# A change to a kernel

A Trainium2 kernel in raw Bass. Each change is traced through the code before it is run; then its result is given, and at the end why.

## The inputs

From the reference program:

~~~python
D_MODEL = 1024
BATCH = 1
SEQ = 512
DEPTH = 2
N_A_LAYERS = DEPTH // 2
N_B_LAYERS = DEPTH - N_A_LAYERS
D_FF = 2816
RWKV_HEAD = 64
RWKV_HEADS = D_MODEL // RWKV_HEAD
LORA_DECAY = 64
LORA_AAA = 64
LORA_GATE = 160
RWKV_LN_EPS = 64e-5
N_SHIFT_MIX = 6
DIFF_HEAD = 64
DIFF_HEADS = D_MODEL // (2 * DIFF_HEAD)
DIFF_V_HEAD = 2 * DIFF_HEAD
Q_BLOCK = 128
NORM_EPS = 1e-6
SUBLN_EPS = 1e-5
DEPTH_2 = 1
GRID_W = 64
CTX_LEN = 256
MLA_HEADS = 8
MLA_NOPE = 64
MLA_ROPE = 32
MLA_V = 64
Q_LORA = 256
KV_LORA = 128
MLA_WIDTH = MLA_HEADS * MLA_V
NA_HEADS = 8
NA_DIM = 64
NA_KR = 8
NA_KC = 16
NA_WIDTH = NA_HEADS * NA_DIM
ROPE_THETA = 10000.0
EPS = 1e-6
KV_SPLITS = (KV_LORA, MLA_ROPE, NA_WIDTH, NA_WIDTH)
Q_SPLITS = (Q_LORA, MLA_WIDTH, NA_WIDTH, NA_WIDTH, D_MODEL, D_MODEL)
KV_COLS = KV_LORA + MLA_ROPE + 2 * NA_WIDTH
IN_WIDTH = KV_COLS + Q_LORA + MLA_WIDTH + 2 * NA_WIDTH + 2 * D_MODEL
_drawn_inputs = setup_inputs
def setup_inputs(seed=0):
    out = dict(first_inputs(seed))
    for name, value in second_inputs(seed + 1).items():
        if name != "x":
            out[name + "_2"] = value
    return out
def setup_inputs(seed=0):
    import zlib
    import numpy as np
    out = dict(_drawn_inputs(seed))
    spreads = {}
    factors = {'ffn_norm': 3.217,
     'mix_norm': 4.511,
     'rwkv_w1': 8.0,
     'rwkv_w2': 8.0,
     'rwkv_a0': 4.823,
     'rwkv_k_k': 64.0,
     'rwkv_k_a': 8.0,
     'rwkv_ln_g': 53.89,
     'rwkv_ln_b': 50.595,
     'kv_norm': 6.767,
     'k_norm': 8.0,
     'diff_q_norm': 8.0,
     'diff_subln': 64.0,
     'ctx_2': 7.004,
     'c_ctx_2': 2.956,
     'b_mod_2': 8.0,
     'norm_g_2': 8.0,
     'g_cq_2': 8.0,
     'w_uq_2': 6.849,
     'g_ckv_2': 8.0,
     'rpb_2': 64.0}
    for name, (base, spread) in spreads.items():
        noise = np.random.default_rng([zlib.crc32(name.encode()), seed]).standard_normal(out[name].shape)
        drawn = base * np.exp(spread * noise) if base else spread * noise
        out[name] = __import__('jax').numpy.asarray(drawn.astype(out[name].dtype))
    for name, factor in factors.items():
        out[name] = (out[name] * factor).astype(out[name].dtype)
    return out
~~~

## The kernel

This version passes the check below. Parts that the changes do not touch are left out, as marked.

~~~python
import math
from contextlib import ExitStack
import numpy as np
import concourse.bass as bass
from concourse import mybir
F32 = mybir.dt.float32
F32R = mybir.dt.float32r
ALU = mybir.AluOpType
ACT = mybir.ActivationFunctionType
AX_X = mybir.AxisListType.X
P = 128
C = 1024
# ... lines 13 to 22 left out
MLA_HEADS, NOPE, ROPE, MLA_V = 8, 64, 32, 64
QK = NOPE + ROPE
# ... lines 25 to 32 left out
MISC_BANK, TURNING = 7, 7
# ... lines 34 to 49 left out
    def at(self, key):
        return self.sem, self.count[key]
    def by(self, key):
        self.made += self.step
        assert self.count[key] == self.made, (key, self.count[key], self.made)
        return self.sem, self.step
    def last(self):
        return self.sem, self.total
class Steps:
    def __init__(self, sem):
        self.sem, self.made = sem, 0
    def by(self):
        self.made += 1
        return self.sem, 1
    def now(self):
        return self.sem, self.made
# ... lines 66 to 80 left out
def program(nc, I, K, out):
    with ExitStack() as ctx:
        def sb(name, shape, dt=F32, on=None):
            return (on or ctx).enter_context(nc.sbuf_tensor(name, shape, dt))
        def signal(name, keys=(), step=1):
            return Signal(ctx.enter_context(nc.semaphore(name)), keys, step)
# ... lines 87 to 117 left out
        span, at = {}, 0
        for n, w in (("ckv", 128), ("kr", 32), ("kb", 512), ("vb", 512), ("cq", 256), ("za", 512),
# ... lines 120 to 150 left out
        layer["cq"] = dense(w_in2, c0=span["cq"][0], c1=span["cq"][1])
        layer["uq"] = dense(w_uq, step=4 * QK)
# ... lines 153 to 169 left out
        jobs, block_jobs, emptied = [], {}, {}
# ... lines 171 to 177 left out
        def add_jobs(stage, bi, by, n, extras=0, paired=False, width=T):
# ... lines 179 to 196 left out
        def add_dense(stage, by, n=None, **kw):
# ... lines 198 to 471 left out
        add_dense("cq", "act")
        for i in range(2):
            squared.expect(("cq", i))
        column_plan("cq")
        operand_plan("cq", 2)
        add_dense("uq", "act", n=4)
        close("uq")
        ATTN_ORDER = woven(MLA_HEADS, 5 * TB, LANES, False)
# ... lines 480 to 533 left out
        rope_in, window_in = signal("rope_in", ("cos", "sin", "swap"), 16), signal("window_in", [0], 16)
# ... lines 535 to 539 left out
        ps = ctx.enter_context(nc.psum_tensor("banks", [P, 8, T], F32))
# ... lines 541 to 547 left out
        attn_sums = {name: sb(f"{name}_sums", [P, MLA_HEADS, TB]) for name in ("mla", "na")}
# ... lines 549 to 633 left out
        with ExitStack() as ph:
            with ExitStack() as ph2:
                mod_tmp = sb("mod_tmp", [P, 3, T], on=ph2)
            o_mla = sb("mla_out", [P, MLA_HEADS // 2, T], on=ph)
            with ExitStack() as ph2:
                ka = sb("mla_keys", [QK, MLA_HEADS, KEYS], on=ph2)
                qa = sb("mla_queries", [QK, MLA_HEADS, T], on=ph2)
                va = sb("mla_values", [P, KEY_TILES, MLA_HEADS * MLA_V], on=ph2)
                with ExitStack() as ph3:
                    cosm = sb("cosines", [QK, T], on=ph3)
                    sinm = sb("sines", [QK, T], on=ph3)
                    small = sb("mla_tmp", [P, 2, T], on=ph3)
                    ckv = sb("ckv_hi", [P, 1, T], F32R, on=ph3), sb("ckv_lo", [P, 1, T], F32R, on=ph3)
                    cckv = sb("cckv_hi", [P, 1, CTX], F32R, on=ph3), sb("cckv_lo", [P, 1, CTX], F32R, on=ph3)
                    cq = sb("cq_hi", [P, 2, T], F32R, on=ph3), sb("cq_lo", [P, 2, T], F32R, on=ph3)
                    swap = sb("swap", [QK, QK], on=ph3)
# ... lines 650 to 665 left out
                gtmp = sb("gated_tmp", [P, 2, T], on=ph2)
        with ExitStack() as ph:
            normed = sb("normed", [P, KC, T], on=ph)
            o_rows = sb("out_rows", [P, TB, C], on=ph)
        f32 = lambda a: a.bitcast(F32)
        joined = lambda a: a.rearrange("p q t -> p (q t)")
        chunks = lambda a: a.rearrange("p (c t) -> p c t", t=CHUNK)
        blocks = lambda a: a.rearrange("p (b t) -> p b t", t=P)
        heads_ = lambda a: a.rearrange("p (q n) -> p q n", n=HEAD)
        two_ident = op[1][:, 2, 0:P]
        LAM_INIT = 0.8 - 0.6 * math.exp(-0.3 * 1)
        def mix_at(n, k):
            if n in ("w1", "r"):
                return rkv[0][:, k]
# ... lines 680 to 685 stand in the diff
                    self.t = [x[:, 4 * lane + i // 2, (i % 2) * HT:(i % 2 + 1) * HT] for i in range(8)]
                    self.ar, self.bt, self.kt = ar_[:, lane], bk_[:, lane, 0], bk_[:, lane, 1]
                    self.av, self.w, self.mq, self.nq = av_[:, lane], blocks(op_raw[:, 0, 4 * lane]), mq_[:, lane], nq_[:, lane]
                    self.bn, self.kn, self.vn = (nat_[:, lane, i] for i in range(3))
                    self.inv, self.inv_t, self.xm, self.mh = (blocks(op[0][:, 4 * lane + i]) for i in range(4))
                    self.ml = blocks(m_lo[:, lane])
                else:
                    first, second = third[:, 0], third[:, 1]
                    paired = lambda a: a.rearrange("p (q a t) -> p q a t", a=2, t=P)
                    self.t = [first[:, i * HT:(i + 1) * HT] for i in range(8)]
                    self.mq, self.nq = paired(first[:, 8 * HT:12 * HT]), paired(second[:, 0:4 * HT])
                    self.ar = paired(second[:, 4 * HT:6 * HT])
                    self.bt, self.kt = second[:, 6 * HT:7 * HT], second[:, 7 * HT:8 * HT]
                    self.av, self.w = blocks(second[:, 8 * HT:10 * HT]), blocks(second[:, 10 * HT:12 * HT])
# ... lines 700 to 706 left out
                                                           self.mq[:, :, 0, :])
                self.sm = stat[:, lane]
                self.last = chunks(self.t[2])[:, :, CHUNK - 1:CHUNK]
        wkv_ready, carry_clear = signal("wkv_constants", [0]), signal("carry_clear", [0])
        rcol_turned, rcol_ready = signal("rstd_turned", [0]), signal("rstd_column_ready", [0])
        lam_sum, lam_dots = signal("lambda_spread", [0]), signal("lambda_dots", ["read", "dots"])
        lam_exp, lam_ready = signal("lambda_exp", [0]), signal("lambda_ready", [0])
        sc_ready = signal("silu_c_ready", [0])
        ctx_turned, ctx_kept = signal("ctx_turned_pe", range(KC)), signal("ctx_kept", range(KC))
        normed_ctx = signal("ctx_normed", range(KC))
        normed_x = signal("x_normed", range(KC))
        mod_ready = signal("mod_ready", [0])
        kr_swapped, kr_sin = signal("rope_key_swapped", [0]), signal("rope_key_sin", [0])
# ... lines 720 to 726 stand in the diff
        def pe_program(pe):
            def fence(stage):
                for sem, value in ends[stage]:
                    pe.wait_ge(sem, value)
            def dense_pass(stage, operand, ready, natural=False, spans=None, extra=None, extra_ready=None, hook=None):
                for bi, ids in enumerate(layer[stage]):
                    width, made = units[ids[0]]["width"], block_jobs[stage, bi]
                    for ui, uid in enumerate(ids):
                        u = units[uid]
                        pe.wait_ge(*weights_lo.at(uid))
                        for j in made:
                            job = jobs[j]
                            c0, m = spans[job["i"]] if spans else (job["i"] * P, P)
# ... lines 740 to 770 left out
            def rms_pass(name, fed, free, tiles=KC, w=T):
                pe.wait_ge(*summed.at((fed, tiles - 1)))
                pe.wait_ge(*free)
                nc.tensor.matmul(ps[:, MISC_BANK, 0:w], ones[:, :], sq_sum[:, 0:w], start=True,
                                 stop=True).then_inc(*rms_sum.by(name))
            def column_sums(name, parts, free):
                c = 0
                pe.wait_ge(*free)
                for sources, w in parts:
                    for tb in range(w // P):
                        for i, src in enumerate(sources):
                            mm = nc.tensor.matmul(ps[:, MISC_BANK, c:c + 1], src[:, tb * P:(tb + 1) * P], ones[:, 0:1],
# ... lines 783 to 785 left out
            def spread(part, c, w=T):
                for tb in range(w // P):
                    mm = nc.tensor.matmul(ps[:, MISC_BANK, tb * P:(tb + 1) * P],
# ... lines 789 to 800 left out
            def head_sums(kind, i, free):
                pe.wait_ge(*head_sq.at((kind, i)))
                pe.wait_ge(*free)
                nc.tensor.matmul(ps[:, MISC_BANK], headsum[:, :], sq[:, i % 2], start=True,
# ... lines 805 to 808 left out
            for i in range(2):
                mm = nc.tensor.transpose(ps[:, MISC_BANK, i * P:(i + 1) * P], packs[:, i], ident[:, :])
# ... lines 811 to 817 left out
                    mm = nc.tensor.transpose(ps[:, jobs[job]["bank"], tb * P:(tb + 1) * P],
                                             x_rows[:, tb, k * P:(k + 1) * P], ident[:, :])
# ... lines 820 to 838 left out
                            mm = nc.tensor.matmul(ps[p0:p0 + c1 - c0, job["bank"]], ring_raw[:, u["ring"], kk, c0:c1],
                                                  mix_at(n, k), start=k == 0, stop=k == KC - 1)
# ... lines 841 to 845 left out
            def between(kind, n, k):
                if kind == "turn":
                    pe.wait_ge(*fill_act.at(("row", n)))
                    for j in range(4):
                        mm = nc.tensor.transpose(ps[:, MISC_BANK, 2 * j:2 * j + 2], row[0:2, j * P:(j + 1) * P], ident[0:2, 0:2])
                    mm.then_inc(*fill_pe.by(("turn", n, 0)))
                elif kind == "mod":
# ... lines 853 to 857 left out
                    mm = nc.tensor.matmul(ps[0:2, MISC_BANK], sc[:, k], ring_raw[:, units[uid]["ring"], k % 2, :],
# ... lines 859 to 861 left out
                else:
# ... lines 863 to 871 left out
                    mm = nc.tensor.matmul(ps[:, MISC_BANK], joined(ring_raw[:, units[uid]["ring"]])[:, k * P:(k + 1) * P],
# ... lines 873 to 884 left out
                def at(event):
                    return m, half, event
# ... lines 887 to 1063 left out
            def first_keys(bi, ui):
                if bi == 0 and ui == 2:
                    rms_pass("kv", "ffn01", rms_root.at("ffn01"))
                    pe.wait_ge(*rms_ready.at("kv"))
                    for tb in range(TB):
                        mm = nc.tensor.matmul(ps[:, MISC_BANK, tb:tb + 1], rstd[0:1, tb * P:(tb + 1) * P], ones[0:1, 0:1],
# ... lines 1070 to 1079 left out
            def first_queries(bi, ui):
                if bi == 0 and ui == 2:
                    rms_pass("q", "ffn10", head_root.at(("k", 7)))
                elif bi == 0 and ui == 3:
                    pe.wait_ge(*lam_in.at(0))
                    pe.wait_ge(*rms_root.at("q"))
                    nc.tensor.matmul(ps[:, MISC_BANK, 0:256], ones[0:1, :], lam[0:1, 0:256], start=True,
# ... lines 1087 to 1091 left out
            def head_columns(i):
# ... lines 1093 to 1095 left out
                for tb in range(TB):
                    c = ((i - HEAD_TAIL) * TB + tb) * 2
                    mm = nc.tensor.matmul(ps[:, MISC_BANK, c:c + 2], sq[:, i % 2, tb * P:(tb + 1) * P],
# ... lines 1099 to 1109 left out
                        mm = nc.tensor.matmul(ps[e * HEAD:(e + 1) * HEAD, jobs[job]["bank"], tb * P:(tb + 1) * P],
                                              head_cols[:, i, tb, e:e + 1].broadcast_to([P, HEAD]), ident[:, :],
                                              start=True, stop=True)
# ... lines 1113 to 1147 left out
            def turn_ctx(bi):
                if 1 <= bi <= 4:
# ... lines 1150 to 1154 left out
                    for k in (2 * bi - 2, 2 * bi - 1):
                        for tb in range(CTX // P):
                            mm = nc.tensor.transpose(ps[:, MISC_BANK, k % 2 * CTX + tb * P:k % 2 * CTX + (tb + 1) * P],
# ... lines 1158 to 1167 left out
            dense_pass("ckv", op, lambda k: op_lo.at(("h", k)), spans=[(0, P), (NOPE, QK)],
# ... lines 1169 to 1174 left out
            pe.wait_ge(*latent_normed.at("ckv"))
# ... lines 1176 to 1178 left out
            pe.wait_ge(*latent_normed.at("cckv"))
            nc.tensor.matmul(ps[0:QK, MISC_BANK], swap[NOPE:QK, :], ka[NOPE:QK, 0, 0:T], start=True,
                             stop=True).then_inc(*kr_swapped.by(0))
            dense_pass("uk", ckv, lambda k: op_lo.at(("ckv", k)), extra=cckv,
                       extra_ready=lambda k: op_lo.at(("cckv", k)))
            dense_pass("uv", ckv, lambda k: op_lo.at(("ckv", k)), natural=True, extra=cckv,
                       extra_ready=lambda k: op_lo.at(("cckv", k)))
            dense_pass("cq", op, lambda k: op_lo.at(("h", k)))
            for i in range(2):
                pe.wait_ge(*squared.at(("cq", i)))
            column_sums("cq", [((sq[:, 0], sq[:, 1]), T)], kr_sin.at(0))
            pe.wait_ge(*rms_inv.at("cq"))
            spread("cq", 0)
            def swaps(bi, ui):
# ... lines 1193 to 1200 stand in the diff
                probs_, turned_ = probs[name]
                for hd, lane, s in ATTN_ORDER:
                    A, B = 2 * lane, 2 * lane + 1
                    flat = ps[:, A:B + 1].rearrange("p a b -> p (a b)")
                    tb, s = divmod(s, 5)
                    if s == 0:
                        if lane % 2 == 0 and tb:
                            pe.wait_ge(*lane_dve[lane].at((name, "o", hd, tb - 1)))
                        elif lane % 2 == 0 and hd >= LANES:
                            pe.wait_ge(*lane_dve[lane].at((name, "o", hd - LANES, TB - 1)))
                        lhs, rhs, rhs_ctx = scores(hd, tb)
                        nc.tensor.matmul(ps[:, A], lhs, rhs, start=True, stop=True)
                        nc.tensor.matmul(ps[:, B, 0:CTX], lhs, rhs_ctx, start=True,
# ... lines 1214 to 1229 left out
            fence("uq")
            pe.wait_ge(*q_done.at(MLA_HEADS - 1))
            pe.wait_ge(*kr_spread.at(0))
            attention("mla", lambda hd, tb: (qa[:, hd, tb * P:(tb + 1) * P], ka[:, hd, 0:T], ka[:, hd, T:KEYS]),
# ... lines 1234 to 1254 left out
                            mm = nc.tensor.matmul(ps[e * HEAD:(e + 1) * HEAD, jobs[job]["bank"], tb * P:(tb + 1) * P],
                                                  attn_sums[name][:, 2 * k + e, tb:tb + 1].broadcast_to([P, HEAD]),
                                                  ident[:, :], start=True, stop=True)
# ... lines 1258 to 1262 left out
            column_sums("final", [((sq_sum,), T)], q_sin.at(MLA_HEADS - 1))
# ... lines 1264 to 1271 left out
                    mm = nc.tensor.transpose(ps[:, jobs[job]["bank"], tb * P:(tb + 1) * P],
                                             normed[:, k, tb * P:(tb + 1) * P], ident[:, :])
                mm.then_inc(*out_turned.by(k))
        def act_program(act):
# ... lines 1276 to 1309 left out
            def root(name, dst, free=None, channels=C, w=T):
# ... lines 1311 to 1313 left out
                nc.scalar.activation(dst, ps[:, MISC_BANK, 0:w], ACT.Sqrt, bias=eps[:, EPS_NORM:EPS_NORM + 1],
                                     scale=1.0 / channels).then_inc(*rms_root.by(name))
            def root_columns(name, n=TB, channels=C):
                act.wait_ge(*rms_sum.at(name))
                nc.scalar.activation(rcols[:, 0:n], ps[:, MISC_BANK, 0:n], ACT.Sqrt, bias=eps[:, EPS_NORM:EPS_NORM + 1],
# ... lines 1319 to 1359 left out
            def head_sqrt(kind, i, free):
# ... lines 1361 to 1363 left out
                nc.scalar.activation(kv_tmp[:, :], ps[:, MISC_BANK], ACT.Sqrt, bias=eps[:, EPS_NORM:EPS_NORM + 1],
# ... lines 1365 to 1401 left out
            for place, (lane, m, half, step) in enumerate(WKV_ORDER):
                for kind, n in FILL_ACT.get(place, ()):
                    act.wait_ge(*fill_pe.at(("mod" if kind == "row" else kind, n, KC - 1)))
                    if kind == "r":
                        if n >= 2:
                            act.wait_ge(*done_in(lane_dve, n - 2, 1, "bonus0"))
                        nc.scalar.activation(op_raw[:, 1, n % 2], ps[:, MISC_BANK], ACT.Copy).then_inc(*fill_act.by(("r", n)))
                    elif kind == "v":
                        nc.scalar.activation(v_[:, n % 2], ps[:, MISC_BANK], ACT.Copy).then_inc(*fill_act.by(("v", n)))
                    else:
                        nc.scalar.activation(row[:, :], ps[0:2, MISC_BANK], ACT.Copy).then_inc(*fill_act.by(("row", n)))
# ... lines 1413 to 1417 left out
                def at(event):
                    return m, half, event
# ... lines 1420 to 1542 left out
            nc.scalar.activation(head_cols.rearrange("p i t e -> p (i t e)"),
                                 ps[:, MISC_BANK, 0:2 * TB * (KC - HEAD_TAIL)], ACT.Sqrt,
# ... lines 1545 to 1601 left out
            square("ckv", 0, small[:, 0], emptied_at(block_jobs["ckv", 0][0]), summed.at(("ffn11", KC - 1)))
            square("ckv", 1, o_mla[:, 2, 0:CTX], emptied_at(block_jobs["ckv", 0][2]), None, w=CTX)
            root_columns("ckv", TB + CTX // P, channels=P)
            put_hi("ckv", 0, ckv[0][:, 0], small[:, 0], latent_normed.at("ckv"), scale=vec("g_ckv_2"))
            put_hi("cckv", 0, cckv[0][:, 0], o_mla[:, 2, 0:CTX], latent_normed.at("cckv"), scale=vec("g_ckv_2"))
# ... lines 1607 to 1620 left out
            convert_all("cq")
            act.wait_ge(*kr_done.at("x"))
            act.wait_ge(*op_lo.at(("cckv", 0)))
            for i, job in enumerate(block_jobs["cq", 0]):
                act.wait_ge(*done_at("cq", 0, i))
                nc.scalar.activation(o_mla[:, i], ps[:, jobs[job]["bank"]], ACT.Copy).then_inc(*evac_a.by(job))
            for i in range(2):
                square("cq", i, o_mla[:, i], emptied_at(block_jobs["cq", 0][i]), rms_sum.at("ckv"))
            root_columns("cq", channels=2 * P)
            for i in range(2):
                put_hi("cq", i, cq[0][:, i], o_mla[:, i], latent_normed.at(("cq", i)), scale=vec("g_cq_2", i))
            for bi, ids in enumerate(layer["uq"]):
                for uid in ids:
                    convert(uid)
                for i, job in enumerate(block_jobs["uq", bi]):
                    act.wait_ge(*done_at("uq", bi, i))
                    nc.scalar.activation(qa[:, 4 * bi + i], ps[0:QK, jobs[job]["bank"]], ACT.Copy).then_inc(*evac_a.by(job))
# ... lines 1638 to 1651 left out
            fence("uq")
            act.wait_ge(*q_done.at(MLA_HEADS - 1))
            attention("mla", QK ** -0.5)
# ... lines 1655 to 1697 left out
            for bi, ids in enumerate(layer["w_out"]):
                for uid in ids:
                    convert(uid)
                for k in range(4 * bi, 4 * bi + 4):
                    square("w_out", k, x[:, k], ready_at("w_out", k), rms_sum.at("cq"))
# ... lines 1703 to 1710 left out
        def dve_program(dve):
# ... lines 1712 to 1731 left out
            def add_square(name, k, free=None, w=T):
# ... lines 1733 to 1737 left out
                else:
                    dve.wait_ge(*summed.at((name, k - 1)))
                    nc.vector.tensor_tensor(sq_sum[:, 0:w], sq_sum[:, 0:w], sq[:, k % 2, 0:w],
                                            ALU.add).then_inc(*summed.by((name, k)))
# ... lines 1742 to 1757 left out
            def ffn(name, rms_name, fed, x_before, new_root=True, side=None):
                for part, (f0, f1) in enumerate(FFN_PARTS):
# ... lines 1760 to 1769 left out
                            nc.vector.tensor_tensor(tmp[:, (2 * bi + i % 2) % 3, i // 2], ps[:, jobs[job]["bank"]],
                                                    rstd[:, :], ALU.mult).then_inc(*evac_d.by(job))
# ... lines 1772 to 1784 left out
                    for bi, ids in enumerate(layer[name, "down", part]):
                        for uid in ids:
                            convert(uid)
                        for i, job in enumerate(block_jobs[(name, "down", part), bi]):
# ... lines 1789 to 1795 left out
                            nc.vector.scalar_tensor_tensor(out=x[:, k], in0=ps[:, jobs[job]["bank"]], scalar=0.5,
                                                           in1=x[:, k], op0=ALU.mult,
                                                           op1=ALU.add).then_inc(*evac_d.by(job))
# ... lines 1799 to 1804 left out
            def head_scale(kind, i, dst, gain_):
                dve.wait_ge(*head_root.at((kind, i)))
                nc.vector.reciprocal(kv_tmp[:, :], kv_tmp[:, :]).then_inc(*dve_own.by())
                dve.wait_ge(*dve_own.now())
# ... lines 1809 to 1812 left out
            nc.vector.tensor_copy(vecs[:, :], ps[:, MISC_BANK, 0:2 * P]).then_inc(*vectors_ready.by(0))
# ... lines 1814 to 1821 left out
                nc.vector.tensor_copy(x[:, k], ps[:, jobs[job]["bank"]]).then_inc(*evac_d.by(job))
# ... lines 1823 to 1828 left out
            nc.vector.memset(h[:, :, 0:1], 0.0).then_inc(*dve_own.by())
            dve.wait_ge(*rms_spread.at("mix"))
            def mix(n, which, k):
                if n == "k":
                    dve.wait_ge(*ready_at(("ffn00", "down", 1), k))
                    nc.vector.scalar_tensor_tensor(out=h[:, k, 1:T + 1], in0=x[:, k], scalar=vec("mix_norm", k),
                                                   in1=ps[:, MISC_BANK], op0=ALU.mult, op1=ALU.mult).then_inc(*dve_own.by())
                    dve.wait_ge(*dve_own.now())
                    nc.vector.tensor_tensor(dx[:, k], h[:, k, 0:T], h[:, k, 1:T + 1],
                                            ALU.subtract).then_inc(*dve_own.by())
                    dve.wait_ge(*dve_own.now())
# ... lines 1840 to 1845 left out
                nc.vector.scalar_tensor_tensor(out=mix_at(n, k), in0=dx[:, k], scalar=vec("rwkv_mu", which * KC + k),
                                               in1=h[:, k, 1:T + 1], op0=ALU.mult,
                                               op1=ALU.add).then_inc(*mixed_made.by((n, k)))
# ... lines 1849 to 1873 left out
            for place, (lane, m, half, step) in enumerate(WKV_ORDER):
                for kind, i in FILL_DVE.get(place, ()):
                    n = 4 * i
                    dve.wait_ge(*fill_pe.at(("turn", i, 0)))
                    nc.vector.tensor_tensor(mod[:, n:n + 4, :], ps[:, MISC_BANK, 0:8].rearrange("p (i j) -> p i j", j=2),
                                            vecs[:, nb + n:nb + n + 4].unsqueeze(2).broadcast_to([P, 4, 2]),
                                            ALU.add).then_inc(*fill_dve.by(("mod", i)))
# ... lines 1881 to 1886 left out
                def at(event):
                    return m, half, event
# ... lines 1889 to 1897 left out
                elif step == "decay":
# ... lines 1899 to 1901 left out
                    nc.vector.tensor_tensor_scan(L.t[1], run[:, :], lw_t, 0.0, ALU.mult,
                                                 ALU.add).then_inc(*by_dve.by(at("cs")))
# ... lines 1904 to 1911 left out
                elif step == "keys":
                    dve.wait_ge(*done_in(lane_act, m, 0, "a"))
                    nc.vector.tensor_scalar(L.t[4], a_t, -1.0, vec("rwkv_k_a", m), ALU.add,
                                            ALU.mult).then_inc(*by_dve.by(at("am")))
                    dve.wait_ge(*by_dve.at(at("am")))
                    nc.vector.scalar_tensor_tensor(out=L.t[4], in0=L.t[4], scalar=1.0, in1=L.k, op0=ALU.add,
# ... lines 1918 to 1953 left out
                elif step == "refine":
                    dve.wait_ge(*by_pe.at(at("rx")))
                    nc.vector.scalar_tensor_tensor(out=L.xm, in0=blocks(ps[:, bank("rx")]), scalar=-1.0,
                                                   in1=f32(two_ident).unsqueeze(1).broadcast_to([P, 4, P]), op0=ALU.mult,
                                                   op1=ALU.add).then_inc(*by_dve.by(at("rx")))
# ... lines 1959 to 1964 left out
                elif step == "gh":
# ... lines 1966 to 1969 left out
                    for j in range(2):
                        dve.wait_ge(*by_pe.at(at(f"gh{j}")))
                        for e in range(2):
# ... lines 1973 to 1976 left out
                            nc.vector.tensor_tensor(gv, pv[:, 0], gv, ALU.add)
                            last = nc.vector.tensor_copy(hv, pv[:, 1])
                        last.then_inc(*by_dve.by(at(f"gh{j}")))
                elif step == "z":
                    dve.wait_ge(*by_pe.at(at("z")))
                    nc.vector.tensor_tensor(blocks(L.t[3]), blocks(ps[:, bank("z"), 0:HT]), L.ar[:, :, 1, :],
                                            ALU.add).then_inc(*by_dve.by(at("z")))
# ... lines 1984 to 1986 left out
                elif step[0] == "s":
# ... lines 1988 to 1992 left out
                    nc.vector.tensor_tensor(dst, ps[:, bank(f"s{c}"), 0:P], L.hbd[:, c],
                                            ALU.add).then_inc(*by_dve.by(at(f"s{c}")))
                elif step == "out":
                    b = bank("out")
                    dve.wait_ge(*by_pe.at(at("out")))
                    nc.vector.tensor_reduce(sm[:, 0:4], heads_(ps[:, b, 0:HT]), AX_X,
                                            ALU.add).then_inc(*by_dve.by(at("sum")))
# ... lines 2000 to 2003 left out
                    nc.vector.tensor_tensor(heads_(L.t[1]), heads_(ps[:, b, 0:HT]),
                                            sm[:, 4:8].unsqueeze(2).broadcast_to([P, 4, HEAD]),
                                            ALU.add).then_inc(*by_dve.by(at("yc")))
                elif step == "var":
                    dve.wait_ge(*by_act.at(at("var")))
                    nc.vector.tensor_reduce(sm[:, 0:4], heads_(L.t[2]), AX_X, ALU.add).then_inc(*by_dve.by(at("vsum")))
# ... lines 2010 to 2015 left out
                elif step == "y":
                    dve.wait_ge(*by_act.at(at("yl")))
                    nc.vector.tensor_tensor(L.t[5], L.t[5], L.t[6], ALU.add).then_inc(*by_dve.by(at("y1")))
# ... lines 2019 to 2022 left out
            nc.vector.scalar_tensor_tensor(out=gain[:, :, :], in0=mod[:, KC:2 * KC, :], scalar=1.0,
                                           in1=vecs[:, ng:ng + KC].unsqueeze(2).broadcast_to([P, KC, 2]),
                                           op0=ALU.add, op1=ALU.mult).then_inc(*mod_ready.by(0))
# ... lines 2026 to 2028 left out
            def add_and_feed(stage, name, gain, k0, x_before, free):
                for bi, ids in enumerate(layer[stage]):
                    for ui, uid in enumerate(ids):
                        convert(uid)
                        if uid == ids[-1]:
                            for i, job in enumerate(block_jobs[stage, bi]):
# ... lines 2035 to 2038 left out
                                nc.vector.tensor_tensor(x[:, k], ps[:, jobs[job]["bank"]], x[:, k],
                                                        ALU.add).then_inc(*evac_d.by(job))
# ... lines 2041 to 2053 left out
            for bi, ids in enumerate(layer["keys"]):
                for ui, uid in enumerate(ids):
                    convert(uid)
                    if bi == 0 and ui == 2:
                        inverse("kv", rstd[:, :])
                        dve.wait_ge(*rcol_turned.at(0))
                        nc.vector.tensor_copy(rcol[:, :], ps[:, MISC_BANK, 0:TB]).then_inc(*rcol_ready.by(0))
# ... lines 2061 to 2066 left out
                    nc.vector.tensor_tensor(kT[:, 4 * bi + i], ps[:, jobs[job]["bank"]], rstd[:, :],
                                            ALU.mult).then_inc(*evac_d.by(job))
# ... lines 2069 to 2077 left out
                                nc.vector.tensor_scalar(V[:, i, bi * T:(bi + 1) * T], ps[:, jobs[job]["bank"]],
                                                        rcol[:, i:i + 1], None, ALU.mult).then_inc(*evac_d.by(job))
# ... lines 2080 to 2085 left out
                                nc.vector.tensor_scalar(V[:, i, bi * T:(bi + 1) * T], ps[:, jobs[job]["bank"]],
                                                        rcol[:, i:i + 1], None, ALU.mult).then_inc(*evac_d.by(job))
# ... lines 2088 to 2094 left out
            nc.vector.tensor_scalar(subln[:, :], vec("diff_subln"), 1.0 - LAM_INIT, None, ALU.mult).then_inc(*dve_own.by())
            for h_ in range(DIFF_HEADS):
                nc.vector.tensor_scalar(q_gain[:, h_:h_ + 1], vec("diff_q_norm"), 1.0 / slope(h_), None,
                                        ALU.mult).then_inc(*dve_own.by())
            for bi, ids in enumerate(layer["q"]):
                for ui, uid in enumerate(ids):
# ... lines 2101 to 2103 left out
                    elif bi == 0 and ui == 3:
                        dve.wait_ge(*lam_sum.at(0))
                        nc.vector.tensor_copy(lam[:, 0:256], ps[:, MISC_BANK, 0:256]).then_inc(*lam_dots.by("read"))
# ... lines 2107 to 2110 left out
                        mul.then_inc(*dve_own.by())
                        dve.wait_ge(*dve_own.now())
                        for j in range(2):
                            dots = nc.vector.tensor_reduce(lam[:, 256 + j:257 + j], lam[:, 128 * j:128 * j + 64], AX_X,
                                                           ALU.add)
                        dots.then_inc(*lam_dots.by("dots"))
                    elif bi == 1 and ui:
                        if ui == 1:
                            dve.wait_ge(*dve_own.now())
# ... lines 2120 to 2124 left out
                    nc.vector.tensor_tensor(q[:, 4 * bi + i], ps[:, jobs[job]["bank"]], rstd[:, :],
                                            ALU.mult).then_inc(*evac_d.by(job))
# ... lines 2127 to 2136 left out
            nc.vector.tensor_tensor(lam[:, 260:261], lam[:, 259:260], lam[:, 258:259], ALU.subtract).then_inc(*dve_own.by())
            dve.wait_ge(*dve_own.now())
            nc.vector.tensor_scalar(lam[:, 261:262], lam[:, 260:261], -LAM_INIT, None, ALU.add).then_inc(*lam_ready.by(0))
# ... lines 2140 to 2142 left out
            for h_, lane, s in DIFF_ORDER:
# ... lines 2144 to 2146 left out
                if tb < TB and s == 0:
                    for c, b in ((0, A), (1, B)):
                        dve.wait_ge(*lane_pe[lane].at(("s", h_, tb, c)))
                        nc.vector.tensor_tensor_reduce(
                            out=S[:, lane, c, 0:n], in0=ps[:, b, 0:n], in1=dist[:, (TB - 1 - tb) * P:T],
                            scale=-0.125 * slope(h_), scalar=3.0e38, op0=ALU.add, op1=ALU.min,
                            accum_out=sm[:, 2 + c:3 + c]).then_inc(*own.by(("bias", h_, tb, c)))
                elif tb < TB and s == 2:
                    dve.wait_ge(*lane_act[lane].at(("exp", h_, tb, 1)))
                    nc.vector.reciprocal(sm[:, 6:8], sm[:, 4:6]).then_inc(*dve_own.by())
                    dve.wait_ge(*dve_own.now())
                    nc.vector.tensor_tensor(sm[:, 8:9], sm[:, 7:8], lam[:, 261:262], ALU.mult)
                    nc.vector.tensor_scalar(S[:, lane, 0, 0:n], S[:, lane, 0, 0:n], sm[:, 6:7], None,
                                            ALU.mult).then_inc(*dve_own.by())
                    dve.wait_ge(*dve_own.now())
                    nc.vector.scalar_tensor_tensor(out=S[:, lane, 0, 0:n], in0=S[:, lane, 1, 0:n], scalar=sm[:, 8:9],
                                                   in1=S[:, lane, 0, 0:n], op0=ALU.mult,
                                                   op1=ALU.add).then_inc(*own.by(("p", h_, tb)))
# ... lines 2165 to 2177 left out
            def put_shifted_lo(name, k, pair, src, shift):
                hi, lo = pair
                dve.wait_ge(*op_hi.at((name, k)))
                nc.vector.scalar_tensor_tensor(out=lo[:, k], in0=src, scalar=shift, in1=f32(hi[:, k]), op0=ALU.add,
                                               op1=ALU.subtract).then_inc(*op_lo.by((name, k)))
            def ctx_side(part, bi):
                if part == 0 and 1 <= bi <= 4:
                    for k in (2 * bi - 2, 2 * bi - 1):
                        dve.wait_ge(*ctx_turned.at(2 * bi - 1))
                        nc.vector.tensor_copy(cT[:, k], ps[:, MISC_BANK, k % 2 * CTX:(k % 2 + 1) * CTX]).then_inc(*ctx_kept.by(k))
# ... lines 2188 to 2207 left out
            for k in range(KC):
                if k >= 3:
                    dve.wait_ge(*op_lo.at(("h", k - 3)))
                nc.vector.scalar_tensor_tensor(out=mod_tmp[:, k % 3], in0=x[:, k], scalar=gain[:, k, 0:1],
                                               in1=ps[:, MISC_BANK], op0=ALU.mult, op1=ALU.mult).then_inc(*normed_x.by(k))
# ... lines 2213 to 2216 left out
            rows = slice(NOPE, QK)
            made_ = block_jobs["ckv", 0]
            for job, dst in zip(made_, (small[:, 0], ka[rows, 0, 0:T], o_mla[:, 2, 0:CTX], ka[rows, 0, T:KEYS])):
                p, w, j = slice(0, P) if jobs[job]["i"] == 0 else rows, dst.shape[1], jobs[job]
                dve.wait_ge(*filled(job))
                nc.vector.tensor_copy(dst, ps[p, j["bank"], j["col"]:j["col"] + w]).then_inc(*evac_d.by(job))
            inverse_columns("ckv", TB + CTX // P)
            dve.wait_ge(*rms_spread.at("ckv"))
            nc.vector.tensor_tensor(small[:, 0], small[:, 0], ps[:, MISC_BANK], ALU.mult).then_inc(*latent_normed.by("ckv"))
            dve.wait_ge(*rms_spread.at("cckv"))
            nc.vector.tensor_tensor(o_mla[:, 2, 0:CTX], o_mla[:, 2, 0:CTX], ps[:, MISC_BANK, 0:CTX],
                                    ALU.mult).then_inc(*latent_normed.by("cckv"))
            dve.wait_ge(*latent_normed.at("ckv"))
            put_lo("ckv", 0, (ckv[0][:, 0], ckv[1][:, 0]), small[:, 0], vec("g_ckv_2"))
            dve.wait_ge(*latent_normed.at("cckv"))
# ... lines 2232 to 2234 left out
            nc.vector.tensor_tensor(o_mla[rows, 1, :], ps[rows, MISC_BANK], sinm[rows, :], ALU.mult).then_inc(*kr_sin.by(0))
            nc.vector.tensor_tensor(ka[rows, 0, 0:T], ka[rows, 0, 0:T], cosm[rows, :], ALU.mult).then_inc(*dve_own.by())
            dve.wait_ge(*dve_own.now())
            dve.wait_ge(*kr_sin.at(0))
            nc.vector.tensor_tensor(ka[rows, 0, 0:T], ka[rows, 0, 0:T], o_mla[rows, 1, :],
                                    ALU.add).then_inc(*kr_done.by("x"))
            for ids in layer["uk"]:
                convert(ids[0])
            convert_all("uv")
            convert_all("cq")
            inverse_columns("cq")
            dve.wait_ge(*rms_spread.at("cq"))
            for i in range(2):
                nc.vector.tensor_tensor(o_mla[:, i], o_mla[:, i], ps[:, MISC_BANK], ALU.mult).then_inc(*latent_normed.by(("cq", i)))
# ... lines 2249 to 2265 stand in the diff
                    A, B, sm, own = 2 * lane, 2 * lane + 1, attn_small[:, lane], lane_dve[lane]
                    flat = ps[:, A:B + 1].rearrange("p a b -> p (a b)")
                    tb, s = divmod(s, 5)
                    if s == 0 and name == "na":
                        e0 = NA_KR - 2 - 2 * tb
                        dve.wait_ge(*lane_pe[lane].at((name, "s", hd, tb)))
                        if tb == 0:
                            dve.wait_ge(*bias_masked.at(hd))
                        nc.vector.tensor_reduce(sm[:, 0:1], ps[:, B, 0:CTX], AX_X, ALU.min).then_inc(*dve_own.by())
                        dve.wait_ge(*dve_own.now())
                        nc.vector.tensor_tensor_reduce(out=ps[:, A], in0=ps[:, A],
                                                       in1=bias[:, lane, e0:e0 + NA_KR, :].rearrange("p e c -> p (e c)"),
                                                       scale=-1.0, scalar=sm[:, 0:1], op0=ALU.add, op1=ALU.min,
                                                       accum_out=sm[:, 1:2]).then_inc(*own.by((name, "bias", hd, tb)))
                    elif s == 1 and name == "mla":
                        dve.wait_ge(*lane_pe[lane].at((name, "s", hd, tb)))
                        nc.vector.tensor_reduce(sm[:, 0:1], flat[:, 0:KEYS], AX_X, ALU.max).then_inc(*dve_own.by())
                        dve.wait_ge(*dve_own.now())
# ... lines 2284 to 2295 left out
            fence("uq")
            attention("mla", o_mla, QK ** -0.5)
# ... lines 2298 to 2305 left out
            for z, o_all in (("a", o_mla), ("b", o_na)):
                convert_all("z" + z)
                for k, job in enumerate(block_jobs["turn_z" + z, 0]):
# ... lines 2309 to 2311 left out
                    nc.vector.tensor_tensor(gtmp[:, k % 2], o_all[:, k], z_[:, k], ALU.mult).then_inc(*dve_own.by())
                    dve.wait_ge(*dve_own.now())
                    dve.wait_ge(*gate_spread.at((z, k)))
                    nc.vector.tensor_tensor(gtmp[:, k % 2], gtmp[:, k % 2], ps[:, jobs[job]["bank"]],
                                            ALU.mult).then_inc(*evac_d.by(job))
                    put_lo("gated_" + z, k, (gated[0][:, k], gated[1][:, k]), gtmp[:, k % 2])
                convert_all("g" + z)
                for bi, ids in enumerate(layer["w_o" + z]):
                    for uid in ids:
                        convert(uid)
                    for i, job in enumerate(block_jobs["w_o" + z, bi]):
# ... lines 2323 to 2326 left out
                            nc.vector.tensor_tensor(y_[:, k], ps[:, jobs[job]["bank"]], g_[:, k],
                                                    ALU.mult).then_inc(*evac_d.by(job))
                        else:
                            nc.vector.tensor_tensor(g_[:, k], ps[:, jobs[job]["bank"]], g_[:, k],
                                                    ALU.mult).then_inc(*evac_d.by(job))
                            dve.wait_ge(*ready_at("w_ob", k))
                            nc.vector.tensor_tensor(y_[:, k], y_[:, k], g_[:, k], ALU.add).then_inc(*yy_made.by(k))
# ... lines 2334 to 2336 left out
            for bi, ids in enumerate(layer["w_out"]):
                for uid in ids:
                    convert(uid)
                for i, job in enumerate(block_jobs["w_out", bi]):
                    k = 4 * bi + i
                    dve.wait_ge(*done_at("w_out", bi, i))
                    nc.vector.scalar_tensor_tensor(out=x[:, k], in0=ps[:, jobs[job]["bank"]],
                                                   scalar=mod[:, 2 * KC + k, 0:1], in1=x[:, k], op0=ALU.mult,
                                                   op1=ALU.add).then_inc(*evac_d.by(job))
                    if k:
                        add_square("w_out", k - 1, rms_sum.at("cq"))
            add_square("w_out", KC - 1, rms_sum.at("cq"))
            inverse_columns("final")
            dve.wait_ge(*rms_spread.at("final"))
            for k in range(KC):
                nc.vector.scalar_tensor_tensor(out=normed[:, k], in0=x[:, k], scalar=vec("final_g_2", k),
                                               in1=ps[:, MISC_BANK], op0=ALU.mult, op1=ALU.mult).then_inc(*final_made.by(k))
# ... lines 2354 to 2359 left out
        def pool_program(pool):
# ... lines 2361 to 2372 left out
            for lane, m, half, step in WKV_ORDER:
                L = Lane(lane, m, half)
                by_act, by_dve, by_pool = lane_act[lane], lane_dve[lane], lane_pool[lane]
                def at(event):
                    return m, half, event
                if step == "pairs":
# ... lines 2379 to 2386 left out
                    nc.gpsimd.tensor_tensor(L.mq[:, :, 0, :], L.mq[:, :, 0, :], i4, ALU.add).then_inc(*by_pool.by(at("mi")))
                    pool.wait_ge(*by_dve.at(at("sd1")))
                    nc.gpsimd.tensor_tensor(L.inv, f32(L.inv), i4, ALU.add).then_inc(*by_pool.by(at("inv")))
# ... lines 2390 to 2392 left out
                elif step == "full":
                    pool.wait_ge(*by_dve.at(at("nv")))
                    nc.gpsimd.tensor_tensor(L.gbd, ident[:, :].unsqueeze(1).broadcast_to([P, 4, P]),
                                            L.last.broadcast_to([P, 4, P]), ALU.mult).then_inc(*by_pool.by(at("g")))
                elif step == "w":
                    pool.wait_ge(*by_act.at(at("w")))
                    nc.gpsimd.memset(L.hbd, 0.0).then_inc(*by_pool.by(at("clear")))
                elif step == "z" and half:
                    pool.wait_ge(*done_in(lane_dve, m, 0, "s3"))
                    nc.gpsimd.tensor_copy(L.sbd[:, 0], carry[:, m % 2]).then_inc(*by_pool.by(at("sb0")))
            rows = slice(NOPE, QK)
            pool.wait_ge(*kr_done.at("x"))
            pool.wait_ge(*emptied_at(block_jobs["ckv", 0][3]))
# ... lines 2406 to 2411 stand in the diff
                pool.wait_ge(*bias_in[s].at((hd, 1)))
                nc.gpsimd.tensor_tensor(bias[:, s], bias[:, s], wmask[:, :].unsqueeze(1).broadcast_to([P, NA_OFF, GRID_W]),
                                        ALU.add).then_inc(*bias_masked.by(hd))
        def sp_program(sp):
            sent = [0]
            def weights(upto):
                while sent[0] < min(len(units), upto):
                    i = sent[0]
                    u = units[i]
                    sent[0] += 1
                    if i >= RAW:
                        was = units[i - RAW]
                        if was["direct"]:
# ... lines 2425 to 2498 left out
            for dst, n in ((cosm, "cos"), (sinm, "sin"), (swap, "swap")):
                nc.sync.dma_start(dst[:, :], K[n]).then_inc(*rope_in.by(n))
            weights(through("uq") + AHEAD)
# ... lines 2502 to 2536 left out
def tables():
# ... lines 2538 to 2553 left out
    cos, sin = np.ones((QK, T), np.float32), np.zeros((QK, T), np.float32)
    swap = np.zeros((QK, QK), np.float32)
    tok = np.arange(T)
    for part, pos in enumerate((tok // GRID_W, tok % GRID_W)):
# ... lines 2558 to 2562 left out
        for c in range(half):
            swap[base + half + c, base + c] = -1.0
            swap[base + c, base + half + c] = 1.0
    t.update(cos=cos, sin=sin, swap=swap)
# ... lines 2567 to 2603 left out
~~~

## The check

Each version is built for the chip and then run in the instruction-level simulator with its race detector on. The run must end, and the outputs must be finite and agree with the reference within bounds. A version can fail by a data race, a semaphore race, a deadlock, NaN or inf, wrong values, a read of memory that it has not written, or a refusal by the build. The simulator fills memory that was never written with NaN and refuses most reads of bytes that still belong to an earlier tile. The race detector takes semaphore waits and drains, with what follows from them, as order. Queue order serves between TensorE's matmuls and transposes, except in the row-tile case below; on another engine it does not order a compute instruction's write after an earlier compute instruction's read, whatever the distance. It also counts as data races, when nothing orders them, two engines on one PSUM bank and 32-partition quadrant, reads included; two matmuls from different row tiles of one tiling mode into one bank and quadrant; and two Pool instructions in which different Q7 cores both read or both write the same 16 partitions, the cores being counted from each operand's start partition. A wait on an engine's compute instruction covers its earlier compute instructions. Most reads of SBUF or PSUM bytes last written under another tensor's name are refused, padding included.

## Change 1, to the kernel above

~~~diff
--- before.py
+++ after.py
@@ -680,6 +680,8 @@
             return rkv[2][:, k] if n in ("a1", "v") else mixed[:, k % 4]
         def slope(h):
             return 8.0 * 2.0 ** (-(h + 1))
+        def swap_bank(hd):
+            return jobs[block_jobs["uq", hd // 4][hd % 4]]["bank"] if hd else MISC_BANK
         class Lane:
             def __init__(self, lane, m, half):
                 if lane < 2:
@@ -720,7 +722,7 @@
         kr_done, kr_spread = signal("rope_key_done", ["x"]), signal("rope_keys_spread", [0])
         latent_normed = signal("latent_normed", ["ckv", "cckv", ("cq", 0), ("cq", 1)])
         q_swapped, q_sin = signal("rope_q_swapped", range(MLA_HEADS)), signal("rope_q_sin", range(MLA_HEADS))
-        q_done = signal("rope_q_done", range(MLA_HEADS))
+        q_done, q_cos = signal("rope_q_done", range(MLA_HEADS)), signal("rope_q_cos", range(MLA_HEADS))
         yy_made = signal("y_made", range(KC))
         final_made = signal("final_normed", range(KC))
         act_own, dve_own, pool_own = steps("act_own"), steps("dve_own"), steps("pool_own")
@@ -1193,8 +1195,9 @@
                 for i in range(4):
                     hd = 4 * bi + i
                     pe.wait_ge(*emptied_at(block_jobs["uq", bi][i]))
-                    pe.wait_ge(*(q_sin.at(hd - 1) if hd else latent_normed.at(("cq", 1))))
-                    nc.tensor.matmul(ps[0:QK, MISC_BANK], swap[:, :], qa[:, hd], start=True,
+                    if hd == 0:
+                        pe.wait_ge(*latent_normed.at(("cq", 1)))
+                    nc.tensor.matmul(ps[0:QK, swap_bank(hd)], swap[:, :], qa[:, hd], start=True,
                                      stop=True).then_inc(*q_swapped.by(hd))
             dense_pass("uq", cq, lambda k: op_lo.at(("cq", k)), spans=[(i * QK, QK) for i in range(4)], hook=swaps)
             def attention(name, scores, value, prev_ready):
@@ -2249,17 +2252,20 @@
             for i in range(2):
                 dve.wait_ge(*latent_normed.at(("cq", i)))
                 put_lo("cq", i, (cq[0][:, i], cq[1][:, i]), o_mla[:, i], vec("g_cq_2", i))
+            def turn_queries(hd):
+                dve.wait_ge(*q_cos.at(hd))
+                dve.wait_ge(*q_sin.at(hd))
+                nc.vector.tensor_tensor(qa[:, hd], qa[:, hd], small[0:QK, hd % 2], ALU.add).then_inc(*q_done.by(hd))
             for bi, ids in enumerate(layer["uq"]):
                 for uid in ids:
                     convert(uid)
                 for hd in range(4 * bi, 4 * bi + 4):
-                    s = small[0:QK, hd % 2]
                     dve.wait_ge(*q_swapped.at(hd))
-                    nc.vector.tensor_tensor(s, ps[0:QK, MISC_BANK], sinm[:, :], ALU.mult).then_inc(*q_sin.by(hd))
-                    nc.vector.tensor_tensor(qa[:, hd], qa[:, hd], cosm[:, :], ALU.mult).then_inc(*dve_own.by())
-                    dve.wait_ge(*dve_own.now())
-                    dve.wait_ge(*q_sin.at(hd))
-                    nc.vector.tensor_tensor(qa[:, hd], qa[:, hd], s, ALU.add).then_inc(*q_done.by(hd))
+                    nc.vector.tensor_tensor(small[0:QK, hd % 2], ps[0:QK, swap_bank(hd)], sinm[:, :],
+                                            ALU.mult).then_inc(*q_sin.by(hd))
+                    if hd:
+                        turn_queries(hd - 1)
+            turn_queries(MLA_HEADS - 1)
             def attention(name, o_all, scale):
                 turned_ = probs[name][1]
                 for hd, lane, s in ATTN_ORDER:
@@ -2406,6 +2412,11 @@
             for hd in range(1, MLA_HEADS):
                 last = nc.gpsimd.tensor_copy(ka[rows, hd, :], ka[rows, 0, :])
             last.then_inc(*kr_spread.by(0))
+            for hd in range(MLA_HEADS):
+                pool.wait_ge(*(q_cos.at(hd - 1) if hd else kr_spread.at(0)))
+                pool.wait_ge(*q_swapped.at(hd))
+                nc.gpsimd.tensor_tensor(qa[:, hd], qa[:, hd], cosm[:, :], ALU.mult).then_inc(*q_cos.by(hd))
+            pool.wait_ge(*q_cos.at(MLA_HEADS - 1))
             pool.wait_ge(*window_in.at(0))
             for hd in range(NA_HEADS):
                 s = hd % LANES
~~~

### Trace

1. Hunks in diff order.
 - `swap_bank(hd)`: MISC_BANK (7) for hd 0, otherwise the PSUM bank of head hd's own "uq" job.
 - `q_cos`: a new signal with 8 keys.
 - PE `swaps`: the wait `q_sin.at(hd - 1)` is dropped. `latent_normed` is kept for hd 0, and the output bank becomes `swap_bank(hd)`.
 - DVE: the cosine product leaves this engine, along with its `dve_own` increment and wait. The sine product reads `swap_bank(hd)` into `small[0:QK, hd % 2]`. The add for head hd-1 (`turn_queries`) now follows the sine product of hd.
 - Pool: eight products `qa[:, hd] * cosm`, each incrementing `q_cos`, placed between the key copies and the window bias.

2. Banks on PE. Can a swap overwrite a bank still in use? For hd 1, `pe.wait_ge(*emptied_at(block_jobs["uq", bi][i]))` waits for ACT's copy out of that same bank, so writing there is ordered after the read. The reverse question is whether a later "uq" job lands in a bank whose swap result DVE has not read. The body that assigns banks in `add_jobs` is left out. `TURNING = 7` suggests heads 0 to 6 take seven banks and head 7 returns to head 0's. Head 0's swap goes to bank 7, which fits that reading, but the unseen lines leave it open.

3. Bank 7 for hd 0. The last DVE reads there are the two "cq" products, and `latent_normed.at(("cq", 1))` covers both. The next printed use under the name `MISC_BANK`, `column_sums("final", ..., q_sin.at(MLA_HEADS - 1))`, waits for sine product 7, which covers the earlier ones. PE enters the "mla" attention only after `q_done.at(MLA_HEADS - 1)`, which follows every sine product on DVE. Bank reuse after "uq" is therefore ordered.

4. Pool operands. `qa` and `cosm` are SBUF float32, [96, 512], starting at partition 0, so no PSUM operand reaches Pool. Does Pool write `qa[:, hd]` while PE reads it as the moving operand? `pool.wait_ge(*q_swapped.at(hd))` closes that. ACT's write of `qa[:, hd]` precedes the swap through `emptied_at`, so it is covered too. For `cosm`, DVE used rows 64 to 95 before `kr_done`, on which Pool waits. The DVE wait for the load is in unseen lines, but it is one DMA signalled by key "cos".

5. Q7 cores. The key copies start at partition 64 and the products at partition 0, so different cores touch partitions 64 to 95. The wait on `kr_spread.at(0)` before hd 0 orders them. Later products share a start and also wait on `q_cos.at(hd - 1)`. The window add follows the wait on `q_cos.at(7)`.

6. Signal counts and cycles. `q_cos.by(0..7)` and `q_done.by(0..7)` run in key order: turn_queries is called with 0 to 6 inside the loop and with 7 after it. For hd 4 the call is `turn_queries(3)`, after block 1's `convert`. Could this lock? PE's swaps need only ACT's evacuation, Pool needs swaps, and DVE needs both. The bi = 1 conversion on DVE waits behind sine product 3 and turn_queries(2), neither of which needs block 1. No cycle is visible.

7. The add. turn_queries(0) reads `qa[:, 0]` and `small[:, 0]`. `q_cos.at(0)` orders the Pool write and `q_sin.at(0)` the sine write. Read after write is sound.

8. The two slots of `small`. Is a slot free when the sine product reuses it? DVE's issue order by hand is:
 - sin 0 writes slot 0.
 - wait q_swapped 1; sin 1 writes slot 1.
 - wait q_cos 0, q_sin 0; turn 0 reads slot 0 and increments `q_done` for key 0.
 - wait q_swapped 2; sin 2 writes slot 0.
 So sin 2 is the very next DVE datapath instruction after the reader of the slot it overwrites.

9. What orders turn 0's read before sin 2's write? The only wait between them is `dve.wait_ge(*q_swapped.at(2))`. Following it back, PE's swap 2 waits on ACT's evacuation of uq job 2 and on nothing from DVE's rotation, because the `q_sin` wait was removed. Even that wait would have named sin 1, which was issued before turn 0. ACT's evacuation of job 2 follows the block's matmuls, which precede the swaps. None of these depends on `q_done` 0.

10. Does another signal name turn 0 or a later DVE instruction? Pool's `q_cos` waits on `q_cos` and `q_swapped` only. `q_done` is awaited in the printed code at key 7 only. The wait `q_sin.at(1)` inside turn 1 comes after sin 2 and names sin 1, which precedes turn 0. Nothing covers it.

11. The old code for comparison: the add of head 0 preceded head 1's cosine product, and `dve.wait_ge(*dve_own.now())` on that product covered the add before sin 2. Both the product and the wait left with this diff.

12. Middle and last trips. Sin 3 writes slot 1 right after turn 1 read it, with only `q_swapped.at(3)` between. At hd 4, block 1's `convert` sits between turn 2 and sin 4; its body is left out and could order that pair. Sin 7 follows turn 5 directly with only `q_swapped.at(7)`. Pairs 2, 3, 5, 6 and 7 contain no unseen code.

13. Whether queue order on DVE could suffice: the check says queue order outside TensorE does not order a write after an earlier read, whatever the distance. The Trainium skill's VectorE page also calls the DRAIN a start-to-start gap and not a data-visibility fence. Adjacent instructions over the same bytes thus remain unordered.

14. Weighing. Banks, Pool operands, cores and counts hold on the printed lines, apart from the unseen bank rotation. The write of `small[0:QK, 0]` by the sine product of head 2, against the read by `turn_queries(0)`, has no ordering on any schedule. A data race on `small` is forecast, first at head 2.

Verdict before the run: it fails with a data race (chance of passing: 5 in 100).

### Result

The version failed with a data race.

~~~text
RaceCondition: Single-core race (core 0)
WRITE(mla_tmp) without proper synchronization with prior op READ(mla_tmp) which is DVE instruction #2194, but this WRITE is only synchronized with DVE instructions through #2192.
Prior Instruction I-9671 : DVE TensorTensor wait:S[rope_q_sin]>=1 out=[dt.float32@mla_queries_set:[[4096, 96], [1, 512]]] in=[dt.float32@mla_queries_set:[[4096, 96], [1, 512]], dt.float32@mla_tmp_set:[[1024, 96], [1, 512]]] op=AluOpType.add  update:S[rope_q_done]++1
Current Instruction I-9673 : DVE TensorTensor wait:S[rope_q_swapped]>=3 out=[dt.float32@mla_tmp_set:[[1024, 96], [1, 512]]] in=[dt.float32@banks_set+512:[[4096, 96], [1, 512]], dt.float32@sines_set:[[512, 96], [1, 512]]] op=AluOpType.mult  update:S[rope_q_sin]++1
~~~

## Trying a fix

Steps 8 to 10 found this fault. READ #2194, I-9671, is `turn_queries(0)`, which raises `rope_q_done`. I-9673, waiting for `rope_q_swapped` >= 3, is head 2's sine product; its order on DVE ends at #2192. Each reuse must await `q_done` of head hd - 2.

~~~diff
--- before.py
+++ after.py
@@ -2262,4 +2262,6 @@
                 for hd in range(4 * bi, 4 * bi + 4):
                     dve.wait_ge(*q_swapped.at(hd))
+                    if hd >= 2:
+                        dve.wait_ge(*q_done.at(hd - 2))
                     nc.vector.tensor_tensor(small[0:QK, hd % 2], ps[0:QK, swap_bank(hd)], sinm[:, :],
                                             ALU.mult).then_inc(*q_sin.by(hd))
~~~

Before sine product hd, DVE now waits for the add of head hd - 2, the last reader of that slot. That add is already issued and needs only Pool's product and an earlier sine product, so no cycle arises, and no count changes. What remains is outside the patch: the unseen bank rotation of the "uq" jobs, and left-out code that may reuse the memory of `cosm`, which Pool now reads. Both look likely to hold. Chance of passing: 88 in 100.

The patched version passed the check.

The pass confirms the missing order on `small`: each slot's last reader is now awaited. The patch cures the race and keeps Pool's products, the bank choice and the delayed add; it undoes no line. The wait also applies at head 4, where the left-out `convert` may already give order, and no run tested that alone. That each reuse must await `q_done` is stricter than the rule: any wait that covers the add before the slot's next write would serve. The forecast guessed at the left-out bank rotation and memory reuse. The patched version was not run on a chip.

## Why change 1 failed

The deciding rule is the check's: queue order outside TensorE does not order a write after an earlier read.

Before the change, head 0's add ran ahead of sine product 1, so `q_sin.at(1)`, awaited by DVE before the add for head 1 and by PE before swap 2, covered it as well as `dve_own.now()` did. With the add issued after sine product 1, `q_sin.at(1)` no longer covers it.

Harm on a chip is not settled: the Trainium skill's VectorE page measures stale reads after writes with no semaphore, while here a write follows a read, and neither version was run on a chip.

The trace in hindsight. Steps 8 to 10 decided the case. Step 11 correctly names one lost protection, but misses that the two waits on `q_sin.at(1)` covered the add in the earlier order.

Step 6 is false in "PE's swaps need only ACT's evacuation": head 0 also waits `latent_normed.at(("cq", 1))`. That wait adds no cycle. Step 10 is false in "Pool's `q_cos` waits on `q_cos` and `q_swapped` only": the product for head 0 waits on `kr_spread.at(0)`, which does not name turn 0 either.

Step 2 left the bank rotation open because the body of `add_jobs` is not printed, and step 12 left head 4 open behind `convert`. The patched version keeps `swap_bank`, the Pool products and the signal order, so for this check its pass settles the bank and deadlock doubts. It does not settle head 4, since the repair adds its wait there too. No run showed a second fault.

To carry over. When work on an engine other than TensorE moves elsewhere or a reader is issued later, list what the old waits covered incidentally, above all the last reader of each rotating scratch slot, and find a wait or an explicit drain that covers that reader before the slot's next write.
